# A change to a kernel

A Trainium2 kernel in raw Bass. Each change is traced through the code before it is run; then its result is given, and at the end why.

## The inputs

From the reference program:

~~~python
D_MODEL = 1024
BATCH = 1
SEQ = 256
DEPTH = 2
N_MIXERS = 2
N_RWKV_LAYERS = (DEPTH + 1) // 2
N_GMLP_LAYERS = DEPTH // 2
N_MEM = 256
RWKV_HEAD = 64
RWKV_HEADS = D_MODEL // RWKV_HEAD
LORA_DECAY = 64
LORA_AAA = 64
LORA_GATE = 160
GN_EPS = 64e-5
GMLP_CHUNK = 128
GMLP_WIDTH = 2 * D_MODEL
GMLP_GROUP_DIM = 128
GMLP_GROUPS = GMLP_WIDTH // GMLP_GROUP_DIM
XATTN_HEADS = 4
XATTN_HEAD_DIM = D_MODEL // XATTN_HEADS
D_FF = 2816
RMS_EPS = 1e-6
N_A_LAYERS = DEPTH // 2
N_B_LAYERS = DEPTH - N_A_LAYERS
A_HEADS = 8
A_KEY_DIM = 128
A_VAL_DIM = D_MODEL // A_HEADS
A_FORGET_DIM = A_HEADS * A_KEY_DIM
A_VAL_WIDTH = A_HEADS * A_VAL_DIM
A_IN_WIDTH = 2 * A_FORGET_DIM + 2 * A_VAL_WIDTH
A_CHUNK = 64
B_WINDOWS = (128, 512, 2048)
B_DILATIONS = (1, 4, 16)
B_GROUPS = 3
B_HEADS = 16
B_HEAD_DIM = D_MODEL // B_HEADS
B_QKV_WIDTH = B_GROUPS * B_HEADS * B_HEAD_DIM
B_BLOCK = 128
NUM_BUCKETS = 32
MAX_DISTANCE = 2048
EPS = 1e-6
_drawn_inputs = setup_inputs
def setup_inputs(seed=0):
    out = dict(first_inputs(seed))
    for name, value in second_inputs(seed + 1).items():
        if name != "x":
            out[name + "_2"] = value
    return out
def setup_inputs(seed=0):
    import zlib
    import numpy as np
    out = dict(_drawn_inputs(seed))
    spreads = {}
    factors = {'mem_norm': 4.624,
     'xattn_norm': 7.285,
     'rwkv_w1': 3.633,
     'rwkv_w2': 3.595,
     'rwkv_k_k': 2.846,
     'rwkv_ln_b': 6.795,
     'gmlp_v_norm': 5.664,
     'k_gain_2': 4.108,
     'b_q_gain_2': 3.857}
    for name, (base, spread) in spreads.items():
        noise = np.random.default_rng([zlib.crc32(name.encode()), seed]).standard_normal(out[name].shape)
        drawn = base * np.exp(spread * noise) if base else spread * noise
        out[name] = __import__('jax').numpy.asarray(drawn.astype(out[name].dtype))
    for name, factor in factors.items():
        out[name] = (out[name] * factor).astype(out[name].dtype)
    return out
~~~

## The kernel

This version passes the check below. Parts that the changes do not touch are left out, as marked.

~~~python
from contextlib import ExitStack
import math
import numpy as np
import concourse.bass as bass
from concourse import mybir
F32 = mybir.dt.float32
F32R = mybir.dt.float32r
I32 = mybir.dt.int32
ALU = mybir.AluOpType
ACT = mybir.ActivationFunctionType
AX = mybir.AxisListType
P = 128
T = 256
D = 1024
NC = D // P
F = 2816
FC = F // P
RING = 4
WIDE = FC // 2
EPS = 1e-6
KB = 1024
# ... lines 22 to 24 left out
    def done(self, ins, label):
        ins.then_inc(self.sem, 1)
        self.n += 1
        self.counts[label] = self.n
    def wait(self, eng, label):
        eng.wait_ge(self.sem, self.counts.get(label, 1))
# ... lines 31 to 37 left out
    at, out = 0, {}
# ... lines 39 to 53 left out
HEAD = 64
# ... lines 55 to 71 left out
def column_masks():
    low = (np.arange(P) < CHUNK).astype(np.float32)
    cols = [low, 1 - low, -low, low - 1, np.full(P, EPS), np.full(P, 64e-5), np.ones(P),
            low * HEAD ** -0.5, (1 - low) * HEAD ** -0.5]
# ... lines 76 to 93 left out
def plan(blocks):
    st = []
    for b in blocks:
# ... lines 97 to 99 left out
        elif b == "mem":
            st.append(Stage("mem_kv", 2 * NC, 1, 8))
        elif b == "rwkv":
# ... lines 103 to 106 left out
        elif b.startswith("xattn"):
            st.extend(Stage(f"{b}_{x}", NC, 1, 8) for x in "qo")
        elif b == "gmlp":
            st.append(Stage("gmlp_uv", 4 * NC, 1, 8))
            st.append(Stage("gmlp_o", NC, 2, 8))
        elif b == "hgrn":
            st.extend(Stage(f"hgrn_{x}", NC, 1, 8) for x in "qfigo")
        elif b == "dil":
# ... lines 115 to 131 left out
GAIN_OF = {"ffn0": "ffn1_norm0", "rwkv": "mix_norm0", "xattn0": "xattn_norm0", "ffn1": "ffn2_norm0",
# ... lines 133 to 136 left out
def run(eng, stage, body, between=None):
# ... lines 138 to 147 left out
    elif full == 1:
# ... lines 149 to 153 left out
class Resources:
    def __init__(self, nc, ctx, io, counts):
# ... lines 156 to 190 left out
        self.bank = [ctx.enter_context(nc.psum_tensor(f"bank{b}", [P, 512], F32)) for b in range(8)]
        self.ident, self.ones, self.head_ones = self.mask("identity"), self.mask("ones"), self.mask("head_ones")
# ... lines 193 to 213 left out
        self.pe_done = Steps(sem("mixer_products"), counts.setdefault("mixer_products", {}))
        self.act_done = Steps(sem("mixer_activations"), counts.setdefault("mixer_activations", {}))
        self.dve_done = Steps(sem("mixer_vectors"), counts.setdefault("mixer_vectors", {}))
        self.pool_done = Steps(sem("mixer_pool"), counts.setdefault("mixer_pool", {}))
        self.loads_before = 0
    def at(self, name, offset, shape, dt=F32):
        size = 4 * int(np.prod(shape[1:]))
        assert offset + size <= self.limit, (name, offset, size, self.limit)
        return self.nc.alloc_sbuf_tensor_at(name, shape, dt, offset=self.base + offset)
# ... lines 223 to 229 left out
class Shared:
# ... lines 231 to 253 left out
    def sp_stage(self, sp, st):
# ... lines 255 to 263 left out
        first = 1 if st.base == 0 else 0
        if first:
            body(0, 0)
        if st.iters - first > 1:
            with sp.Fori(first, st.iters) as i:
                body(i, 0)
        elif st.iters > first:
            body(first, 0)
# ... lines 272 to 274 left out
    def pe_slab(self, pe, s, bank, moving, ready=None, chunks=range(NC), first=True, whole=True, spare=3):
        k, q = self.k, s % RING
        pe.wait_ge(k.lo_ready, s + 1)
        pe.wait_ge(k.banks_freed, RING + s + 1 - spare)
        out = bank[:, :T]
        for kc in chunks:
            if ready:
                ready(kc)
            xh, xl = moving(kc)
            wh, wl = (w[:, q, kc * P:(kc + 1) * P] for w in (k.hi, k.lo))
            last = kc == NC - 1
            pe.matmul(out, wh, xh, start=first and kc == 0, stop=False)
            pe.matmul(out, wh, xl, start=False, stop=False)
            mm = pe.matmul(out, wl, xh, start=False, stop=last)
        if whole:
            mm.then_inc(k.slab_used, 1)
# ... lines 291 to 306 left out
    def pe_stage(self, pe, st, moving, ready, between=None, after_first=None):
        k = self.k
        def body(i, after_first=None):
            for q in range(RING):
# ... lines 311 to 317 left out
                for kc in range(st.width):
                    if q < st.per_tile:
                        ready(kg, kc)
                    xh, xl = moving(kg, kc)
                    wh, wl = (w[:, q, kc * P:(kc + 1) * P] for w in (k.hi, k.lo))
                    first, last = kg == kc == 0, kg == st.per_tile - 1 and kc == st.width - 1
                    pe.matmul(out, wh, xh, start=first, stop=False)
                    pe.matmul(out, wh, xl, start=False, stop=False)
                    mm = pe.matmul(out, wl, xh, start=False, stop=last)
# ... lines 327 to 332 left out
        elif after_first:
# ... lines 334 to 428 left out
    def norm(self, eng, e):
# ... lines 430 to 434 left out
        elif e == "act":
# ... lines 436 to 444 left out
    def __init__(self, sh, name, order, nxt, keys_next=False, keys_now=False):
        self.sh, self.k, self.n, self.next_gain = sh, sh.k, order, nxt
# ... lines 447 to 449 left out
        sh, k = self.sh, self.k
        sh.pe_first_stage(pe, self.st_in)
        done = 2 + FC * self.n
# ... lines 453 to 456 left out
        sh, k, st = self.sh, self.k, self.st_in
# ... lines 458 to 476 left out
        sh, k, st = self.sh, self.k, self.st_in
# ... lines 478 to 505 left out
class Memory:
    def __init__(self, sh):
        self.sh, self.k, self.st = sh, sh.k, sh.stage["mem_kv"]
# ... lines 509 to 521 left out
        sh = self.sh
        sh.pe_first_stage(pe, self.st)
    def pe_values(self, pe):
        k = self.k
        for b in range(4):
            pe.wait_ge(k.banks_freed, RING + self.st.base + NC + 2 * b + 2)
            for j in range(4):
                c, half = 2 * b + j // 2, j % 2
                ins = pe.transpose(k.bank[4 + b][:, j * P:(j + 1) * P], self.VT[:, c, half * P:(half + 1) * P], k.ident)
            k.pe_done.done(ins, f"mem.vt{b}")
    def act_start(self, act):
        sh, k = self.sh, self.k
        sh.prep_all(act, "act", self.M, "mem_norm", wait=lambda _: act.wait_ge(k.mem_loaded, 16))
        sh.norm(act, "act")
    def act_finish(self, act):
        sh, k = self.sh, self.k
        sh.act_stage(act, self.st)
        for b in range(4):
            k.pe_done.wait(act, f"mem.vt{b}")
# ... lines 541 to 544 left out
        sh, k = self.sh, self.k
# ... lines 546 to 549 left out
        sh, k = self.sh, self.k
# ... lines 551 to 557 left out
class CrossAttention:
    HEADS, DH = 4, 256
    def __init__(self, sh, name, nxt):
        self.sh, self.k, self.name, self.next_gain = sh, sh.k, name, nxt
# ... lines 562 to 570 left out
    def pe(self, pe):
        sh, k, n = self.sh, self.k, self.name
# ... lines 573 to 586 left out
        def output(h):
            k.act_done.wait(pe, f"{n}.et{h}")
            if h:
                k.dve_done.wait(pe, f"{n}.ol{h - 1}")
# ... lines 591 to 597 left out
        for h in range(self.HEADS):
# ... lines 599 to 605 left out
            for slots in range(2):
                for half in range(2):
                    j = 2 * slots + half
                    ins = pe.transpose(k.bank[6][:, j * P:(j + 1) * P],
                                       self.E[:, h % 2, half, slots * P:(slots + 1) * P], k.ident)
            k.pe_done.done(ins, f"{n}.t{h}")
        output(self.HEADS - 1)
        sh.pe_stage(pe, self.so, lambda kg, kc: (self.Oh[:, kc, :], self.Ol[:, kc, :]),
                    lambda kg, kc: k.dve_done.wait(pe, f"{n}.ol{kc // 2}"))
    def act(self, act):
        sh, k, n = self.sh, self.k, self.name
# ... lines 617 to 639 left out
    def dve(self, dve):
        sh, k, n = self.sh, self.k, self.name
# ... lines 642 to 649 left out
        def low(h):
            k.act_done.wait(dve, f"{n}.oh{h}")
            k.dve_done.done(dve.tensor_tensor(self.Ol[:, 2 * h:2 * h + 2, :].rearrange("p c t -> p (c t)"), k.bank[7][:],
                                              self.Oh[:, 2 * h:2 * h + 2, :].rearrange("p c t -> p (c t)").bitcast(F32),
                                              ALU.subtract), f"{n}.ol{h}")
# ... lines 655 to 668 left out
class GatedMlp:
    G = 16
    def __init__(self, sh, name, nxt):
        self.sh, self.k, self.next_gain = sh, sh.k, nxt
# ... lines 673 to 689 left out
    def pe(self, pe):
        sh, k, G = self.sh, self.k, self.G
# ... lines 692 to 699 left out
        for b in range(8):
            k.dve_done.wait(pe, f"g.vn{2 * b + 1}")
            if b >= 4:
                k.act_done.wait(pe, f"g.vt{b - 4}")
            for j in range(4):
                g, chunk = 2 * b + j // 2, j % 2
                ins = pe.transpose(k.bank[b % 4][:, j * P:(j + 1) * P], self.V[:, g, chunk * P:(chunk + 1) * P], k.ident)
            k.pe_done.done(ins, f"g.vt{b}")
        k.dve_done.wait(pe, "g.ws")
        for b in range(8):
            k.act_done.wait(pe, f"g.vt{b}")
# ... lines 711 to 721 left out
    def act(self, act):
        sh, k, st = self.sh, self.k, self.uv
# ... lines 724 to 739 left out
        for b in range(8):
            k.pe_done.wait(act, f"g.vt{b}")
            out = self.VT[:, 4 * b:4 * b + 4, :].rearrange("p a d -> p (a d)")
            k.act_done.done(act.activation(out, k.bank[b % 4][:], ACT.Copy), f"g.vt{b}")
# ... lines 744 to 748 left out
        sh, k, st = self.sh, self.k, self.uv
# ... lines 750 to 779 left out
        self.sh, self.k, self.next_gain = sh, sh.k, nxt
# ... lines 781 to 795 left out
class Hgrn2:
    H = 8
    def __init__(self, sh, name, nxt):
        self.sh, self.k, self.next_gain = sh, sh.k, nxt
# ... lines 800 to 806 left out
        self.S = k.at("hS", 24 * KB, [P, 2 * self.H, P])
# ... lines 808 to 812 left out
    def pe(self, pe):
        sh, k, H = self.sh, self.k, self.H
# ... lines 815 to 817 left out
        for b in range(4):
# ... lines 819 to 821 left out
            for j in range(4):
                c, half = 2 * b + j // 2, j % 2
                ins = pe.transpose(k.bank[4 + b][:, j * P:(j + 1) * P], self.V[:, c, half * P:(half + 1) * P], k.ident)
            k.pe_done.done(ins, f"h.vt{b}")
        n = 0
        def gram(label, left, right, count):
            nonlocal n
            for b in range(count // 4):
# ... lines 830 to 832 left out
                elif n == 1:
                    k.act_done.wait(pe, f"h.vt{b}")
# ... lines 835 to 851 left out
        last = n - 1
        for b in range(4):
            bank = k.bank[4 + b]
            if b == 0:
                for j in range(4):
                    k.dve_done.wait(pe, f"h.take{last - 1}.{j}")
                for j in range(2):
                    k.dve_done.wait(pe, f"h.take{last}.{j}")
                for j in range(4):
                    k.act_done.wait(pe, f"h.vt{j}")
# ... lines 862 to 881 left out
        sh.pe_stage(pe, sh.stage["hgrn_o"], lambda kg, kc: (self.Oh[:, kc, :], self.Ol[:, kc, :]),
                    lambda kg, kc: k.dve_done.wait(pe, f"h.ol{kc // 2}"))
    def act(self, act):
        sh, k, H = self.sh, self.k, self.H
# ... lines 886 to 913 left out
        for b in range(4):
            k.pe_done.wait(act, f"h.vt{b}")
            dst = self.VT[:, :, 2 * b * P:(2 * b + 2) * P].rearrange("p h (c j) -> p c h j", c=2)
            d(act.activation(dst, k.bank[4 + b][:].rearrange("p (c h j) -> p c h j", c=2, h=2), ACT.Copy), f"h.vt{b}")
# ... lines 918 to 937 left out
    def dve(self, dve):
        sh, k, H, C = self.sh, self.k, self.H, self.C
# ... lines 940 to 1002 left out
        subtract(0, L[0])
        project("g", self.G)
        dve.wait_ge(k.proj_act, NC)
        for n, lv in enumerate(L):
            if n + 1 < len(L):
                subtract(n + 1, L[n + 1])
            multiply(n, lv)
            if n:
                take(n - 1, f"pair{L[n - 1]}")
        n = len(L)
        a = self.LV[(n + 1) % 3]
        k.pe_done.wait(dve, f"h.gram{n - 2}.3")
        ref = self.CUM[:, :, P - 1:P].broadcast_to([P, NC, P])
        k.dve_done.done(dve.tensor_tensor(a[:, :, :P], self.CUM[:, :, :P], ref, ALU.subtract), f"h.d{n + 1}")
        take(n - 1, f"pair{L[-1]}")
        take(n, "identity")
        k.act_done.wait(dve, f"h.el{n + 1}")
        k.dve_done.done(dve.tensor_tensor(a[:, :, P:], a[:, :, P:], self.Q[:, :, P:], ALU.mult), f"h.lvr{n + 1}")
        k.dve_done.done(dve.tensor_tensor(a[:, :, :P], a[:, :, :P], self.K[:, :, :P], ALU.mult), f"h.lv{n + 1}")
        for b in range(2):
            k.pe_done.wait(dve, f"h.gram{n + 1}.{b}")
            ps = k.bank[4 * ((n + 1) % 2) + b][:].rearrange("p (u t) -> p u t", u=4)
            k.dve_done.done(dve.tensor_copy(self.SX[:, 4 * b:4 * b + 4, :], ps), f"h.take{n + 1}.{b}")
        dve.wait_ge(k.proj_act, 2 * NC)
        for b in range(4):
            k.act_done.wait(dve, f"h.y{b}")
            sl = slice(2 * b, 2 * b + 2)
            d(dve.scalar_tensor_tensor(self.Y[:, sl, :], self.Y[:, sl, :], k.v1("a_out_gain", 0), self.G[:, sl, :],
                                       ALU.mult, ALU.mult), f"h.yg{b}")
        k.act_done.wait(dve, "h.ostd")
        k.dve_done.done(dve.reciprocal(self.S8[:], self.S8[:]), "h.or")
        for b in range(5):
            if b < 4:
                k.pe_done.wait(dve, f"h.back{b}")
                sl = slice(2 * b, 2 * b + 2)
                k.dve_done.done(dve.tensor_tensor(self.Y[:, sl, :], self.Y[:, sl, :], k.bank[b][:].rearrange("p (h t) -> p h t", h=2),
                                                  ALU.mult), f"h.o32{b}")
            if b:
                k.act_done.wait(dve, f"h.oh{b - 1}")
                sl = slice(2 * b - 2, 2 * b)
                k.dve_done.done(dve.tensor_tensor(self.Ol[:, sl, :], self.Y[:, sl, :], self.Oh[:, sl, :].bitcast(F32), ALU.subtract),
                                f"h.ol{b - 1}")
        sh.dve_resid(dve, sh.stage["hgrn_o"], 1.0, self.next_gain)
class Dilated:
    ORDER = tuple((x, g) for x in "kqv" for g in range(GROUPS))
    def __init__(self, sh, name, nxt):
        self.sh, self.k, self.next_gain = sh, sh.k, nxt
        k, a = sh.k, sh.k.A0
        nc = k.nc
        self.base = sh.stage["dil_k0"].base
        self.so = sh.stage["dil_o"]
        self.K = [k.at(f"dK{z}", a + 3 * z * KB, [P, GROUPS, T]) for z in range(2)]
        self.RK = k.at("dRK", a + 6 * KB, [P, GROUPS, T])
        self.KSQ = k.at("dKSQ", a + 9 * KB, [P, GROUPS, T])
        self.Q = [k.at(f"dQ{z}", a + (12 + 3 * z) * KB, [P, GROUPS, T]) for z in range(2)]
        self.QSQ = k.at("dQSQ", a + 18 * KB, [P, GROUPS, T])
# ... lines 1059 to 1065 stand in the diff
        self.RR = k.at("dRR", a + 38 * KB, [P, T])
        self.B = [k.at(f"dB{z}", (86 + 6 * z) * KB, [P, 2, GROUPS, T]) for z in range(2)]
        self.BT = k.at("dBT", 98 * KB, [BUCKETS + GROUPS, REACH])
        self.BL = k.at("dBL", 99 * KB + 512, [BUCKETS + GROUPS, 48])
        self.BR = k.at("dBR", 100 * KB, [48, REACH])
        self.PT = k.at("dPT", 102 * KB, [P, 2, 9, P])
        self.Oh = k.at("dOh", 32 * KB, [P, NC, T], F32R)
        self.Ol = k.at("dOl", 111 * KB, [P, NC, T], F32R)
        self.bias = nc.dram_tensor("dil_bias", (48, REACH), F32).ap()
        self.loads = 32 + k.loads_before
        k.loads_before += 32
    def slab(self, c, x, g):
# ... lines 1078 to 1083 stand in the diff
            for x, g in self.ORDER:
                s = self.slab(c, x, g)
                sp.wait_ge(k.lo_ready, s - (RING - 1))
                sh.sp_slab(sp, s % RING, sh.stage[f"dil_{x}{g}"].row + c)
    def pe(self, pe):
        sh, k = self.sh, self.k
        n = sh.split_n["pe"]
        sh.split_n["pe"] += NC
        for c in range(NC):
            for i, (x, g) in enumerate(self.ORDER):
                s = self.slab(c, x, g)
                if x == "q":
                    sh.pe_slab(pe, s, self.bank(s), lambda kc: (k.Hh[:, kc, :], k.Hl[:, kc, :]),
                               (lambda kc: pe.wait_ge(k.h_lo, n + kc + 1)) if c == g == 0 else None)
                else:
                    sh.pe_slab(pe, s, self.bank(s), lambda kc: (k.Kh[:, kc, :], k.Kl[:, kc, :]),
                               (lambda kc: pe.wait_ge(k.kv_lo, kc + 1)) if c == i == 0 else None)
                if c == 0 and i == 0:
                    pe.wait_ge(k.mixer_loads, self.loads)
                    k.pe_done.done(pe.matmul(k.bank[7][:48, :REACH], self.BL[:], self.BT[:], start=True, stop=True), "d.bias")
                if c == 0 and i == 1:
# ... lines 1105 to 1144 stand in the diff
        k.act_done.wait(pe, f"d.ksq{c}")
# ... lines 1146 to 1151 stand in the diff
        k.pe_done.done(ins, f"d.ks{c}")
    def pe_query_sums(self, pe, c):
        k = self.k
        k.act_done.wait(pe, f"d.qsq{c}")
        k.act_done.wait(pe, f"d.rk{c}")
        for half in range(2):
            for g in range(GROUPS):
                o = 2 * (GROUPS * half + g)
                ins = pe.matmul(k.bank[3][:, o:o + 2], self.QSQ[:, g, (1 - half) * P:(2 - half) * P], k.sel[:, 0:2],
                                start=True, stop=True)
        k.pe_done.done(ins, f"d.qs{c}")
    def pe_values(self, pe, c):
        k = self.k
        k.dve_done.wait(pe, f"d.v{c}")
# ... lines 1166 to 1171 stand in the diff
                out = k.bank[7][:, j * P:(j + 1) * P] if j < 4 else k.bank[3][:, (j - 4) * P:(j - 3) * P]
                ins = pe.transpose(out, self.VF[:, g, half * P:(half + 1) * P], k.ident)
        k.pe_done.done(ins, f"d.vt{c}")
# ... lines 1175 to 1180 stand in the diff
            pe.wait_ge(k.rstd_ready, self.sh.norm_n["pe"])
        f, z = slice(e * HEAD, (e + 1) * HEAD), c % 2
        for g in range(GROUPS):
            b, o = 4 + g // 2, (g % 2) * T
            pe.matmul(k.bank[b][:, o:o + T], self.Q[z][f, g, :P], self.K[z][f, g, :], start=True, stop=True)
            ins = pe.matmul(k.bank[6][:, g * P:(g + 1) * P], self.Q[z][f, g, P:], self.K[z][f, g, :P], start=True, stop=True)
        k.pe_done.done(ins, f"d.s{u}")
    def pe_transposes(self, pe, u):
        k = self.k
        k.act_done.wait(pe, f"d.exp{u}")
        for j in range(9):
            ins = pe.transpose(k.bank[4 + j // 4][:, (j % 4) * P:(j % 4 + 1) * P], self.S[:, u % 2, j, :], k.ident)
        k.pe_done.done(ins, f"d.t{u}")
    def pe_output(self, pe, u):
# ... lines 1195 to 1208 stand in the diff
                ins = pe.matmul(out, self.PT[:, e, 3 * half + j, :], self.VT[:, key_half, g, f], start=j == 0, stop=j == n - 1)
        k.pe_done.done(ins, f"d.o{u}")
# ... lines 1211 to 1219 stand in the diff
        d = lambda ins, label: k.act_done.done(ins, label)
        act.dma_start(self.BT[:], k.io["bias_table"]).then_inc(k.mixer_loads, 16)
        act.dma_start(self.BL[:], k.io["bias_rows"]).then_inc(k.mixer_loads, 16)
        for c in range(NC):
            for i, (x, g) in enumerate(self.ORDER):
                s = self.slab(c, x, g)
                sh.act_hi(act, s + RING, s % RING, 8, s // RING + 1)
                if c == 0 and i == 1:
                    k.pe_done.wait(act, "d.bias")
                    d(act.activation(self.BR[:], k.bank[7][:48, :REACH], ACT.Copy), "d.bias")
                    k.act_done.wait(act, "d.bias")
                    act.dma_start(self.bias, self.BR[:]).then_inc(k.mixer_stores, 16)
                    sh.norm(act, "act")
# ... lines 1233 to 1271 stand in the diff
    def act_load(self, act, c):
        k = self.k
        if c >= 2:
            k.dve_done.wait(act, f"d.add{2 * (c - 2) + 1}")
        for e in range(2):
            src = bass.AP(self.bias.tensor, (2 * c + e) * REACH, [[1, P], [16 * REACH, GROUPS], [1, T]])
            act.dma_start(self.B[c % 2][:, e], src).then_inc(k.pair_loaded[c % 2], 16)
    def act_key_scales(self, act, c):
        k = self.k
        k.pe_done.wait(act, f"d.ks{c}")
        eps = k.col(C_EPS)
        k.act_done.done(act.activation(self.RK[:, :2, :].rearrange("p g t -> p (g t)"), k.bank[7][:], ACT.Ln, bias=eps,
                                       scale=1.0 / HEAD), f"d.lk{c}")
        k.act_done.done(act.activation(self.RK[:, 2, :], k.bank[3][:, :T], ACT.Ln, bias=eps, scale=1.0 / HEAD), f"d.lk{c}")
        k.act_done.wait(act, f"d.lk{c}")
        k.act_done.done(act.activation(self.RK[:], self.RK[:], ACT.Exp, scale=-0.5), f"d.rk{c}")
    def act_query_scales(self, act, c):
        k = self.k
        k.pe_done.wait(act, f"d.qs{c}")
        r = self.RQ[:, c % 2].rearrange("p h g e -> p (h g e)")
        k.act_done.done(act.activation(r, k.bank[3][:, :12], ACT.Ln, bias=k.col(C_EPS), scale=1.0 / HEAD), f"d.lq{c}")
        k.act_done.wait(act, f"d.lq{c}")
        k.act_done.done(act.activation(r, r, ACT.Exp, scale=-0.5), f"d.rq{c}")
    def act_values(self, act, c):
        k = self.k
        k.pe_done.wait(act, f"d.vt{c}")
        flat = self.VT[:].rearrange("p h g f -> p (h g f)")
        k.act_done.done(act.activation(flat[:, :512], k.bank[7][:], ACT.Copy), f"d.vt{c}")
        k.act_done.done(act.activation(flat[:, 512:], k.bank[3][:, :T], ACT.Copy), f"d.vt{c}")
    def act_exp(self, act, u):
        k, e = self.k, u % 2
        k.dve_done.wait(act, f"d.nmax{u}")
        for half in range(2):
            s = self.S[:, e, 3 * half:3 + 6 * half, :]
            k.act_done.done(act.activation(s, s, ACT.Exp, bias=self.st[:, 1, e, half:half + 1],
                                           accum_out=self.st[:, 2, e, half:half + 1]), f"d.exp{u}")
    def act_probabilities(self, act, u):
        k = self.k
        k.pe_done.wait(act, f"d.t{u}")
        for b, n in ((0, 4), (1, 4), (2, 1)):
# ... lines 1312 to 1318 stand in the diff
        k = self.k
        k.pe_done.wait(act, f"d.ot{c}")
        k.act_done.done(act.activation(self.out(self.Oh, c), self.turned(), ACT.Copy), f"d.oh{c}")
    def dve(self, dve):
        sh, k = self.sh, self.k
        d = lambda ins, label: k.dve_done.done(ins, label)
        kg, qg = (k.vec[:, COL[n]:COL[n] + GROUPS] for n in ("k_gain", "q_gain"))
        d(dve.scalar_tensor_tensor(self.GG[:], kg, HEAD ** -0.5, qg, ALU.mult, ALU.mult), "d.gg")
        for c in range(NC):
            z = c % 2
            for i, (x, g) in enumerate(self.ORDER):
                s = self.slab(c, x, g)
                if c == 0 and x == "q" and g == 0:
                    k.act_done.wait(dve, "d.rr")
                dve.wait_ge(k.slab_used, s + 1)
                bank = self.bank(s)[:, :T]
                if x == "k":
                    ins = dve.tensor_tensor(self.K[z][:, g, :], bank, k.RKV[:], ALU.mult)
                elif x == "q":
                    ins = dve.tensor_tensor(self.Q[z][:, g, :], bank[:, ::-1], self.RR[:], ALU.mult)
                else:
                    ins = dve.tensor_tensor(self.VF[:, g, :], bank, k.RKV[:], ALU.mult)
                ins.then_inc(k.banks_freed, 1)
                if g == GROUPS - 1:
                    dve.wait_ge(k.banks_freed, RING + s + 1)
                    d(dve.engine_nop(), {"k": f"d.kraw{c}", "q": f"d.qraw{c}", "v": f"d.v{c}"}[x])
# ... lines 1345 to 1366 stand in the diff
    def dve_keys(self, dve, c):
        k = self.k
        k.act_done.wait(dve, f"d.rk{c}")
        for g in range(GROUPS):
            x = self.K[c % 2][:, g, :]
            k.dve_done.done(dve.scalar_tensor_tensor(x, x, self.GG[:, g:g + 1], self.RK[:, g, :], ALU.mult, ALU.mult), f"d.k{c}")
    def dve_bias(self, dve, u):
        k, c, e = self.k, u // 2, u % 2
        dve.wait_ge(k.pair_loaded[c % 2], 32 * (c // 2 + 1))
        k.act_done.wait(dve, f"d.rq{c}")
        k.pe_done.wait(dve, f"d.s{u}")
        s, B, R = self.S[:, e], self.B[c % 2][:, e], self.RQ[:, c % 2]
        for g in range(GROUPS):
            b, o = 4 + g // 2, (g % 2) * T
            k.dve_done.done(dve.scalar_tensor_tensor(
                s[:, 3 + 2 * g:5 + 2 * g, :], k.bank[b][:, o:o + T].rearrange("p (h t) -> p h t", h=2), R[:, 1, g, e:e + 1],
                B[:, g, :].rearrange("p (h t) -> p h t", h=2), ALU.mult, ALU.add), f"d.add{u}")
            k.dve_done.done(dve.scalar_tensor_tensor(s[:, g, :], k.bank[6][:, g * P:(g + 1) * P], R[:, 0, g, e:e + 1],
                                                     B[:, g, P:], ALU.mult, ALU.add), f"d.add{u}")
        k.dve_done.wait(dve, f"d.add{u}")
        for half in range(2):
            k.dve_done.done(dve.tensor_reduce(self.st[:, 0, e, half:half + 1], s[:, 3 * half:3 + 6 * half, :], AX.XY, ALU.max),
                            f"d.max{u}")
        k.dve_done.wait(dve, f"d.max{u}")
        k.dve_done.done(dve.tensor_scalar(self.st[:, 1, e, :], self.st[:, 0, e, :], -1.0, None, ALU.mult), f"d.nmax{u}")
    def dve_normalize(self, dve, u):
        k, e = self.k, u % 2
        k.act_done.wait(dve, f"d.exp{u}")
        k.dve_done.done(dve.reciprocal(self.st[:, 3, e, :], self.st[:, 2, e, :]), f"d.rs{u}")
# ... lines 1396 to 1403 stand in the diff
        k.act_done.wait(dve, f"d.oh{c}")
        k.dve_done.done(dve.tensor_tensor(self.out(self.Ol, c), self.turned(), self.out(self.Oh, c).bitcast(F32), ALU.subtract),
                        f"d.ol{c}")
class Rwkv7:
    DECAY = math.exp(-0.5)
    LEVELS = 5
    def __init__(self, sh, name, nxt):
        self.sh, self.k, self.next_gain = sh, sh.k, nxt
        k = sh.k
        self.st = {x: sh.stage[f"rwkv_{x}"] for x in "rkvo"}
        def big(n, kb, dt=F32):
            return k.at("r" + n, kb * KB, [P, NC, T], dt)
        self.H, self.DX = big("H", 0), big("DX", 8)
        self.split = {"r": (big("Sah", 16, F32R), big("Sal", 24, F32R)), "v": (big("Sbh", 32, F32R), big("Sbl", 40, F32R))}
        self.split["k"] = self.split["r"]
        self.XR, self.XW, self.XA = big("XR", 64), big("XW", 80), big("XA", 48)
        self.XG, self.XK, self.XV = big("XG", 104), big("XK", 56), big("XV", 64)
        self.R, self.K, self.V, self.SIG, self.A, self.G = (big(n, kb) for n, kb in
            (("R", 72), ("K", 80), ("V", 48), ("SIG", 88), ("A", 96), ("G", 56)))
        self.W1 = k.at("rW1", 112 * KB, [P, NC, LORA_W])
        self.A1 = k.at("rA1", 114 * KB, [P, NC, LORA_A])
        self.G1 = k.at("rG1", 96 * KB, [P, NC, LORA_G])
        self.LT = k.at("rLT", 116 * KB, [P, 2, T])
        self.LG = k.at("rLG", 112 * KB, [P, 2, T])
        self.W2 = k.at("rW2", 32 * KB, [P, D])
        self.A2 = k.at("rA2", 36 * KB, [P, D])
        self.G2 = k.at("rG2", 40 * KB, [P, 2, D])
        self.KN, self.TA, self.SQ = big("KN", 104), big("TA", 0), big("SQ", 8)
        self.CS, self.PP, self.BV, self.PI = big("CS", 16), big("PP", 24), big("BV", 64), big("PI", 72)
        self.TOH = k.at("rTOH", 112 * KB, [16, NC, P])
        self.S16 = k.at("rS16", 116 * KB, [16, T])
        self.AR = k.at("rAR", 0, [P, NC, 2, 2, P])
        self.BK = k.at("rBK", 16 * KB, [P, NC, 2, 2, T])
        s = 72
        self.LN = [k.at(f"rLN{z}", (s + 18 * z) * KB, [P, 2, 2, 2, P]) for z in range(2)]
        self.MQ = [k.at(f"rMQ{z}", (s + 18 * z + 4) * KB, [P, 2, 2, 2, P]) for z in range(2)]
        self.D = [k.at(f"rD{z}", (s + 18 * z + 8) * KB, [P, 4, P]) for z in range(2)]
        self.DT = [k.at(f"rDT{z}", (s + 18 * z + 10) * KB, [P, 4, P]) for z in range(2)]
        self.AX = [k.at(f"rAX{z}", (s + 18 * z + 12) * KB, [P, 2, 4, HEAD]) for z in range(2)]
        self.VT = [k.at(f"rVT{z}", (s + 18 * z + 14) * KB, [P, 2, P]) for z in range(2)]
        self.BKT = [k.at(f"rBKT{z}", (s + 18 * z + 15) * KB, [P, 3, 2, P]) for z in range(2)]
        self.E = [k.at(f"rE{lv}", (108 + 2 * lv) * KB, [P, 4, P]) for lv in range(self.LEVELS)]
        self.LOWER = k.at("rLOWER", 118 * KB, [P, self.LEVELS, 64])
        self.PT = k.at("rPT", 119 * KB + 256, [P, NC, 4])
        self.YC, self.YSQ = big("YC", 72), big("YSQ", 80)
        self.TOH2 = k.at("rTOH2", 88 * KB, [16, NC, P])
        self.S16b = k.at("rS16b", 92 * KB, [16, T])
        self.Oh, self.Ol = big("Oh", 96, F32R), big("Ol", 104, F32R)
        self.loads = [k.loads_before + 16 * n for n in (8, 9, 10)]
        k.loads_before += 16 * 10
    def pe(self, pe):
        sh, k, st = self.sh, self.k, self.st
        sh.norm(pe, "pe")
        def project(x, between=None):
            hi, lo = self.split[x]
# ... lines 1459 to 1463 left out
        for x, w, bank, cols, src in (("w", self.W1, 5, slice(0, 64), self.XW), ("a", self.A1, 6, slice(0, 64), self.XA),
                                      ("g", self.G1, 7, slice(0, 128), self.XG), ("h", self.G1, 4, slice(128, 160), self.XG)):
# ... lines 1466 to 1558 left out
        sh.pe_stage(pe, st["o"], lambda kg, kc: (self.Oh[:, kc, :], self.Ol[:, kc, :]),
                    lambda kg, kc: k.dve_done.wait(pe, f"r.ol{kc // 2}"))
# ... lines 1561 to 1564 left out
    def pe_before(self, pe, c):
        k, z, AR, BK = self.k, c % 2, self.AR, self.BK
        def freed(steps, label, first_steps, first_label):
            if c >= 2:
                steps.wait(pe, f"{label}{c - 2}")
            elif c == 1:
# ... lines 1571 to 1591 left out
        def t():
            freed(k.dve_done, "r.u", k.act_done, "r.t1")
            for hf in range(2):
                pe.transpose(k.bank[5][:, hf * P:(hf + 1) * P], AR[:, c, hf, 0, :], k.ident)
                ins = pe.transpose(k.bank[5][:, (2 + hf) * P:(3 + hf) * P], self.V[:, c, hf * P:(hf + 1) * P], k.ident)
            k.pe_done.done(ins, f"r.t1{c}")
            freed(k.dve_done, "r.ht", k.act_done, "r.t2")
            for kind in range(2):
                for hf in range(2):
                    for e in range(2):
                        o = (2 * kind + hf) * P + e * HEAD
                        ins = pe.matmul(k.bank[6][:, o:o + HEAD], BK[:, c, kind, e, hf * P:(hf + 1) * P],
                                        k.ident[:, e * HEAD:(e + 1) * HEAD], start=True, stop=True)
# ... lines 1605 to 1616 left out
    def pe_invert(self, pe, c):
# ... lines 1618 to 1620 left out
        for lv in range(1, self.LEVELS + 1):
# ... lines 1622 to 1633 left out
            def cc(lv=lv, a=a, b=b):
# ... lines 1635 to 1637 left out
                elif c:
# ... lines 1639 to 1720 left out
    def act(self, act):
        sh, k, st = self.sh, self.k, self.st
# ... lines 1723 to 1801 left out
        d(act.activation(self.S16b[:], k.bank[4][:16, :T], ACT.Sqrt, bias=k.cols[:16, C_GN_EPS:C_GN_EPS + 1], scale=1.0 / HEAD), "r.ystd")
# ... lines 1803 to 1829 left out
        for hf, bank in ((0, 7), (1, 2)):
# ... lines 1831 to 1841 left out
    def dve(self, dve):
        sh, k, st = self.sh, self.k, self.st
# ... lines 1844 to 1944 left out
        for b in range(4):
# ... lines 1946 to 1948 left out
            d(dve.scalar_tensor_tensor(halves(self.YC[:, sl, :]), ps, -1.0 / HEAD, self.AR[:, sl, :, 0, :], ALU.mult, ALU.add), f"r.yc{b}")
# ... lines 1950 to 1961 left out
        for b in range(4):
            k.act_done.wait(dve, f"r.oh{b}")
            sl = slice(2 * b, 2 * b + 2)
            d(dve.tensor_tensor(self.Ol[:, sl, :], self.YC[:, sl, :], self.Oh[:, sl, :].bitcast(F32), ALU.subtract), f"r.ol{b}")
# ... lines 1966 to 2017 left out
    def pool(self, pool):
        sh, k, st = self.sh, self.k, self.st
# ... lines 2020 to 2027 left out
        ident4 = bcast(k.ident, 4)
# ... lines 2029 to 2051 left out
    def pool_after(self, pool, c):
# ... lines 2053 to 2055 left out
        k.pool_done.done(pool.tensor_tensor(g, g, bcast(k.ident, 2), ALU.add), f"r.gti{c}")
# ... lines 2057 to 2069 left out
def program(nc, io, blocks, counts):
    with ExitStack() as ctx:
        k = Resources(nc, ctx, io, counts)
        sh = Shared(k, blocks)
        first = GAIN_OF[[b for b in blocks if b != "mem"][0]]
        st0 = sh.stages[0]
        memory = Memory(sh) if "mem" in blocks else None
        sh.memory = memory
# ... lines 2078 to 2081 left out
        def _(sp):
# ... lines 2083 to 2087 left out
            for st in sh.stages:
# ... lines 2089 to 2092 left out
                elif not (st.name.startswith("dil_") and st.name != "dil_o"):
# ... lines 2094 to 2104 left out
        def _(act):
# ... lines 2106 to 2112 left out
            for c in range(NC):
                act.wait_ge(k.x_loaded[c // (NC // 2)], 16)
                sh.prep(act, "act", k.X, first, c, split=first not in UNSPLIT)
                if c % 2 and not prelude_mem:
                    sh.act_hi(act, c // 2, c // 2, st0.width, 0)
            sh.prepped("act", split=first not in UNSPLIT)
# ... lines 2119 to 2121 left out
        def _(dve):
# ... lines 2123 to 2132 left out
            for c in range(NC):
                dve.wait_ge(k.x_loaded[c // (NC // 2)], 16)
                sh.prep(dve, "dve", k.X, first, c, split=first not in UNSPLIT)
                if c % 2 and not prelude_mem:
                    sh.dve_lo(dve, c // 2, c // 2, st0.width)
            sh.prepped("dve", split=first not in UNSPLIT)
# ... lines 2139 to 2157 left out
def lay_out(a, blocks):
# ... lines 2159 to 2199 left out
    for st in plan(blocks)[0]:
        if st.name.startswith("ffn_in"):
            w8.append(slabs(ffn[int(st.name[-1])][0], 8, gate_up))
        elif st.name.startswith("ffn_out"):
# ... lines 2204 to 2209 left out
def extra_layout(out, a):
# ... lines 2211 to 2221 left out
    feature = np.arange(D) // HEAD
# ... lines 2223 to 2236 left out
~~~

## The check

Each version is built for the chip and then run in the instruction-level simulator with its race detector on. The run must end, and the outputs must be finite and agree with the reference within bounds. A version can fail by a data race, a semaphore race, a deadlock, NaN or inf, wrong values, a read of memory that it has not written, or a refusal by the build. The simulator fills memory that was never written with NaN and refuses most reads of bytes that still belong to an earlier tile.

## Change 1, to the kernel above

~~~diff
--- before.py
+++ after.py
@@ -1059,7 +1059,7 @@
         self.VF = k.at("dVF", a + 21 * KB, [P, GROUPS, T])
         self.VT = k.at("dVT", a + 24 * KB, [P, 2, GROUPS, P])
         self.S = k.at("dS", a + 27 * KB, [P, 2, 9, P])
-        self.OS = k.at("dOS", a + 36 * KB, [P, 2, P])
+        self.OS = [k.at(f"dOS{z}", a + (36 + 3 * z) * KB, [P, 2, P]) for z in range(2)]
         self.st = k.at("dst", a + 37 * KB, [P, 4, 2, 2])
         self.RQ = k.at("dRQ", a + 37 * KB + 64, [P, 2, 2, GROUPS, 2])
         self.GG = k.at("dGG", a + 37 * KB + 192, [P, GROUPS])
@@ -1078,6 +1078,8 @@
         return self.base + 9 * c + self.ORDER.index((x, g))
     def bank(self, s):
         return self.k.bank[(s - self.base) % 3]
+    def bank_o(self, u):
+        return self.k.bank[3 if u < 2 * NC - 1 else 4]
     def sp(self, sp):
         sh, k = self.sh, self.k
         for c in range(NC):
@@ -1105,40 +1107,43 @@
                     sh.norm(pe, "pe")
                 if c and i == 0:
                     self.pe_values(pe, c - 1)
-                    self.pe_scores(pe, 2 * c - 2)
-                if c >= 2 and i == 1:
+                    self.pe_transposes(pe, 2 * c - 2)
+                if c and i == 1:
+                    self.pe_scores(pe, 2 * c - 1)
+                if c and i == 2:
+                    self.pe_output(pe, 2 * c - 2)
+                if i == 3:
+                    self.pe_key_sums(pe, c)
+                if c and i == 4:
+                    self.pe_transposes(pe, 2 * c - 1)
+                if c >= 2 and i == 5:
                     self.pe_heads(pe, c - 2)
-                if c and i == 3:
-                    self.pe_transposes(pe, 2 * c - 2)
-                if c and i == 4:
-                    self.pe_output(pe, 2 * c - 2)
-                    self.pe_scores(pe, 2 * c - 1)
-                if i == 5:
-                    self.pe_key_sums(pe, c)
+                if i == 6:
+                    self.pe_query_sums(pe, c)
+                    self.pe_scores(pe, 2 * c)
                 if c and i == 7:
-                    self.pe_transposes(pe, 2 * c - 1)
-                if i == 7:
-                    self.pe_query_sums(pe, c)
-                if c and i == 8:
                     self.pe_output(pe, 2 * c - 1)
         moving = lambda kc: (self.Oh[:, kc, :], self.Ol[:, kc, :])
         ready = lambda kc: k.dve_done.wait(pe, f"d.ol{kc}")
         s, last = self.so.base, NC - 1
         self.pe_values(pe, last)
-        self.pe_scores(pe, 2 * last)
-        for m in range(2):
-            sh.pe_slab(pe, s + m, k.bank[m], moving, ready, chunks=range(last - 1), whole=False)
+        self.pe_transposes(pe, 2 * last)
+        sh.pe_slab(pe, s, k.bank[0], moving, ready, chunks=range(last - 1), whole=False)
+        self.pe_scores(pe, 2 * last + 1)
+        sh.pe_slab(pe, s + 1, k.bank[1], moving, chunks=range(last - 1), whole=False)
+        self.pe_output(pe, 2 * last)
         self.pe_heads(pe, last - 1)
-        self.pe_transposes(pe, 2 * last)
-        self.pe_output(pe, 2 * last)
-        self.pe_scores(pe, 2 * last + 1)
         sh.pe_slab(pe, s + 2, k.bank[2], moving, chunks=range(last - 1), whole=False)
+        k.dve_done.wait(pe, f"d.o{2 * last}")
+        sh.pe_slab(pe, s + 3, k.bank[3], moving, chunks=range(last - 1), whole=False, spare=RING)
         self.pe_transposes(pe, 2 * last + 1)
+        for m in range(4):
+            sh.pe_slab(pe, s + m, k.bank[m], moving, ready, chunks=range(last - 1, last), first=False, whole=False, spare=RING)
         self.pe_output(pe, 2 * last + 1)
         self.pe_heads(pe, last)
-        for m in range(3):
-            sh.pe_slab(pe, s + m, k.bank[m], moving, ready, chunks=range(last - 1, NC), first=False)
-        for m in range(3, NC):
+        for m in range(4):
+            sh.pe_slab(pe, s + m, k.bank[m], moving, ready, chunks=range(last, NC), first=False, spare=RING)
+        for m in range(4, NC):
             sh.pe_slab(pe, s + m, k.bank[m % RING], moving, spare=RING)
     def pe_key_sums(self, pe, c):
         k = self.k
@@ -1146,6 +1151,8 @@
         k.act_done.wait(pe, f"d.vt{c - 1}" if c else "d.bias")
         if c:
             k.dve_done.wait(pe, f"d.o{2 * c - 2}")
+        if c >= 3:
+            k.dve_done.wait(pe, f"d.ol{c - 3}")
         for g in range(GROUPS):
             out = k.bank[7][:, g * T:(g + 1) * T] if g < 2 else k.bank[3][:, :T]
             ins = pe.matmul(out, k.head_ones, self.KSQ[:, g, :], start=True, stop=True)
@@ -1166,6 +1173,8 @@
         k.act_done.wait(pe, f"d.rq{c}")
         if c:
             k.dve_done.wait(pe, f"d.o{2 * c - 1}")
+        if c >= 2:
+            k.dve_done.wait(pe, f"d.ol{c - 2}")
         for half in range(2):
             for g in range(GROUPS):
                 j = GROUPS * half + g
@@ -1175,6 +1184,7 @@
     def pe_scores(self, pe, u):
         k, c, e = self.k, u // 2, u % 2
         k.dve_done.wait(pe, f"d.k{c}")
+        k.dve_done.wait(pe, f"d.qraw{c}")
         if u:
             k.act_done.wait(pe, f"d.pt{u - 1}")
         else:
@@ -1195,14 +1205,11 @@
         k, c, e = self.k, u // 2, u % 2
         k.act_done.wait(pe, f"d.vt{c}")
         k.act_done.wait(pe, f"d.pt{u}")
-        if e:
-            k.act_done.wait(pe, f"d.rq{c + 1}" if c + 1 < NC else f"d.vt{c}")
-            k.dve_done.wait(pe, f"d.o{u - 1}")
-        elif c:
-            k.dve_done.wait(pe, f"d.ol{c - 1}")
+        if e and c + 1 < NC:
+            k.act_done.wait(pe, f"d.rq{c + 1}")
         f = slice(e * HEAD, (e + 1) * HEAD)
         for half in range(2):
-            out = k.bank[3][:, half * HEAD:(half + 1) * HEAD]
+            out = self.bank_o(u)[:, half * HEAD:(half + 1) * HEAD]
             n = GROUPS * (half + 1)
             for j in range(n):
                 g, key_half = (j, 0) if half == 0 else (j // 2, j % 2)
@@ -1211,9 +1218,11 @@
     def pe_heads(self, pe, c):
         k = self.k
         k.dve_done.wait(pe, f"d.o{2 * c + 1}")
-        k.act_done.wait(pe, f"d.vt{min(c + 1, NC - 1)}")
+        k.act_done.wait(pe, f"d.rk{c + 2}" if c + 2 < NC else f"d.vt{NC - 1}")
+        if c == NC - 1:
+            k.dve_done.wait(pe, f"d.ol{c - 1}")
         for half in range(2):
-            ins = pe.transpose(k.bank[3][:, half * P:(half + 1) * P], self.OS[:, half, :], k.ident)
+            ins = pe.transpose(k.bank[7][:, half * P:(half + 1) * P], self.OS[c % 2][:, half, :], k.ident)
         k.pe_done.done(ins, f"d.ot{c}")
     def act(self, act):
         sh, k = self.sh, self.k
@@ -1233,39 +1242,37 @@
                     act.preload_act_table_set("natural_log_exp_and_others")
                     act.wait_ge(k.rstd_ready, sh.norm_n["act"])
                     d(act.activation(self.RR[:], k.R[:, ::-1], ACT.Copy), "d.rr")
-                if c == 0 and i == 4:
+                if c == 0 and i == 3:
                     act.wait_ge(k.mixer_stores, 16)
                     self.act_load(act, 0)
-                    self.act_load(act, 1)
                 if c and i == 0:
+                    self.act_probabilities(act, 2 * c - 2)
                     self.act_values(act, c - 1)
-                if c and i == 1:
-                    self.act_exp(act, 2 * c - 2)
-                if c >= 2 and i == 2:
-                    self.act_heads(act, c - 2)
-                if i == 3:
+                if i == 2:
                     k.dve_done.wait(act, f"d.kraw{c}")
                     d(act.activation(self.KSQ[:], self.K[c % 2][:], ACT.Square), f"d.ksq{c}")
-                if c and i == 3:
-                    self.act_probabilities(act, 2 * c - 2)
-                if c and i == 5:
+                if c and i == 2:
                     self.act_exp(act, 2 * c - 1)
-                if c and i == 5 and c + 1 < NC:
+                if i == 3:
+                    self.act_key_scales(act, c)
+                if i == 3 and c + 1 < NC:
                     self.act_load(act, c + 1)
-                if i == 6:
+                if c and i == 4:
+                    self.act_probabilities(act, 2 * c - 1)
+                if i == 5:
                     k.dve_done.wait(act, f"d.qraw{c}")
                     d(act.activation(self.QSQ[:], self.Q[c % 2][:], ACT.Square), f"d.qsq{c}")
-                    self.act_key_scales(act, c)
-                if c and i == 7:
-                    self.act_probabilities(act, 2 * c - 1)
-                if i == 8:
+                if c >= 2 and i == 5:
+                    self.act_heads(act, c - 2)
+                if i == 6:
                     self.act_query_scales(act, c)
+                if i == 7:
+                    self.act_exp(act, 2 * c)
         last = NC - 1
+        self.act_probabilities(act, 2 * last)
         self.act_values(act, last)
-        self.act_exp(act, 2 * last)
+        self.act_exp(act, 2 * last + 1)
         self.act_heads(act, last - 1)
-        self.act_probabilities(act, 2 * last)
-        self.act_exp(act, 2 * last + 1)
         self.act_probabilities(act, 2 * last + 1)
         self.act_heads(act, last)
         sh.act_resid(act, self.so, self.next_gain)
@@ -1312,7 +1319,7 @@
             k.act_done.done(act.activation(self.PT[:, u % 2, 4 * b:4 * b + n, :],
                                            k.bank[4 + b][:, :n * P].rearrange("p (a t) -> p a t", a=n), ACT.Copy), f"d.pt{u}")
     def turned(self):
-        return self.k.bank[3][:, :T].rearrange("p (h t) -> p h t", h=2)[:, :, ::-1]
+        return self.k.bank[7][:, :T].rearrange("p (h t) -> p h t", h=2)[:, :, ::-1]
     def out(self, t, c):
         return t[:, c, :].rearrange("p (h t) -> p h t", h=2)
     def act_heads(self, act, c):
@@ -1345,22 +1352,22 @@
                 sh.dve_lo(dve, s + RING, s % RING, 8)
                 if c == 0 and i == 1:
                     sh.norm(dve, "dve")
-                if c and i == 0:
-                    self.dve_bias(dve, 2 * c - 2)
-                if c >= 2 and i == 2:
+                if c and i == 1:
+                    self.dve_bias(dve, 2 * c - 1)
+                if c and i == 2:
+                    self.dve_normalize(dve, 2 * c - 2)
+                if i == 4:
+                    self.dve_keys(dve, c)
+                if i == 6:
+                    self.dve_bias(dve, 2 * c)
+                if c >= 2 and i == 6:
                     self.dve_heads(dve, c - 2)
-                if c and i == 4:
-                    self.dve_normalize(dve, 2 * c - 2)
-                    self.dve_bias(dve, 2 * c - 1)
-                if i == 7:
-                    self.dve_keys(dve, c)
-                if c and i == 8:
+                if c and i == 7:
                     self.dve_normalize(dve, 2 * c - 1)
         last = NC - 1
-        self.dve_bias(dve, 2 * last)
+        self.dve_bias(dve, 2 * last + 1)
+        self.dve_normalize(dve, 2 * last)
         self.dve_heads(dve, last - 1)
-        self.dve_normalize(dve, 2 * last)
-        self.dve_bias(dve, 2 * last + 1)
         self.dve_normalize(dve, 2 * last + 1)
         self.dve_heads(dve, last)
         sh.dve_resid(dve, self.so, 1.0, self.next_gain)
@@ -1396,8 +1403,8 @@
         k.dve_done.wait(dve, f"d.rs{u}")
         k.pe_done.wait(dve, f"d.o{u}")
         for half in range(2):
-            k.dve_done.done(dve.tensor_scalar(self.OS[:, half, e * HEAD:(e + 1) * HEAD],
-                                              k.bank[3][:, half * HEAD:(half + 1) * HEAD],
+            k.dve_done.done(dve.tensor_scalar(self.OS[u // 2 % 2][:, half, e * HEAD:(e + 1) * HEAD],
+                                              self.bank_o(u)[:, half * HEAD:(half + 1) * HEAD],
                                               self.st[:, 3, e, half:half + 1], None, ALU.mult), f"d.o{u}")
     def dve_heads(self, dve, c):
         k = self.k
~~~

### Trace

1. Hunks in order.
- `OS` becomes two 1 KiB tensors, at a+36 KB and a+39 KB.
- `bank_o(u)`: bank 3, but bank 4 for u=15.
- PE schedule per pair c and step i is reordered. The epilogue starts four output slabs (banks 0-3) early, in three passes over chunks.
- `pe_key_sums` and `pe_values` gain `d.ol` waits; `pe_scores` gains `d.qraw`.
- `pe_output` drops its `d.o{u-1}` and `d.ol{c-1}` waits and uses `bank_o`.
- `pe_heads` and `turned` move from bank 3 to bank 7, with new waits.
- ACT and DVE schedules are reordered to match; `dve_normalize` uses the two-slot `OS` and `bank_o`.

2. Space. `[P, 2, P]` fp32 is 1024 bytes per partition. `RR` is at a+38 KB, 256·4 = 1 KiB, so it ends at a+39 KB where `OS[1]` starts; `st`, `RQ`, `GG` lie in a+37 KB. `OS[1]` ends at a+40 KB. The next printed buffer above is `B[0]` at 86 KB, clear of it if `A0` ≤ 46 KB. The value of `A0` is left out. This remains an open risk, not a finding.

3. Schedule for c=3.
- PE: (3,0) values 2, transposes 4; (3,1) scores 5; (3,2) output 4; (3,3) key sums 3; (3,4) transposes 5; (3,5) heads 1; (3,6) query sums 3, scores 6; (3,7) output 5.
- ACT: 0 pt4, vt2; 2 ksq3, exp5; 3 rk3, load 4; 4 pt5; 5 qsq3, heads 1; 6 rq3; 7 exp6.
- DVE: 1 bias 5; 2 normalize 4; 4 keys 3; 6 bias 6, heads 1; 7 normalize 5.

4. Does any wait form a cycle? bias 5 needs s5 (PE 3,1), which needs pt4 (ACT 3,0), t4 (PE 3,0), exp4 (ACT 2,7), nmax4 (DVE 2,6). normalize 4 needs o4 (PE 3,2), which needs vt2 and pt4. Key sums 3 needs ksq3 (ACT step 2, after `d.kraw3`, which DVE signals before its extras) and o4 (DVE step 2). rk3 follows; keys 3 follows rk3. exp5, t5, pt5 run at steps 2, 4, 4. Scores 6 needs k3, qraw3, pt5, all from step 5 or earlier. bias 6 needs rq3 and s6, neither needing DVE step 6. heads 1 needs o3 (DVE 2,7) and rk3; its `oh` arrives at ACT step 5, before DVE step 6. Every edge goes to an earlier step, or forward within one step.

5. Does slab back-pressure close a cycle? `pe_slab` waits `RING + s + 1 - spare`, the evacuation of s-3, and `lo_ready` from DVE step s-4. PE may thus run three steps ahead of DVE extras. No extra needs an extra later than its own step, so no cycle closes here. The bodies of `act_hi` and `dve_lo` are left out.

6. Bank 3 for c=3. values 2 waits `d.rq2` and `d.o3`; output 4 waits `d.vt2`; key sums 3 waits `d.o4`; query sums 3 waits `d.rk3`; output 5 waits `d.rq{c + 1}` = rq3 (c=2 there); values 3 waits `d.o5`. Each label's count is that of its last increment, so both halves are covered. The removed waits in `pe_output` are accounted for: o4 comes through key sums 3, and heads no longer use the bank.

7. Bank 7. values 2 waits `d.ol0`; key sums 3 waits `d.vt2`; heads 1 waits `d.rk3`, issued after both Ln reads of the key sums; values 3 waits `d.ol1`. Between heads 1's two readers, DVE waits `d.oh1`, so ACT and DVE do not read the bank together. The Trainium skill's PSUM page makes even two reads collide, and that wait covers it. First trips: values 0 and 1 and key sums 0-2 have no conflicting heads before them. heads 0 comes at (2,5), and values 2 waits `d.ol0`.

8. Banks 4-6. Scores u waits pt(u-1); transposes u waits exp u, which follows the last bias read through nmax u. Closed. Bank 4 in output 15: its transposed probabilities are read under pt15, which output 15 waits on.

9. Is `OS` overwritten early? normalize 4 writes `OS[0]`; its previous reader, heads 0, is PE (2,5), ahead of output 4 at (3,2). The Trainium skill's tensor-engine page says matmuls complete in program order, so `d.o4` from PE covers that read. Last: normalize 14 writes `OS[1]`, read by heads 5 at (7,5), before output 14. heads 6 reads `OS[0]`, meanwhile untouched.

10. Other single and double buffers.
- `VT`: act_values 2 at (3,0) follows PE vt2, later than output 3 at (2,7).
- `PT[u%2]`: pt4 follows t4, later than output 2 at (2,2).
- `S[u%2]`: bias 6 waits s6, after transposes 4.
- `K`/`Q` slot c%2: evacuated under `slab_used` at (c,0) on, after scores 2c-3 at (c-1,1).
- `RK`: rk3 follows key sums, which waited o4, later than keys 2.
- `RQ[1]` for c=3: rq3 follows qraw3, later than bias 3 at DVE (2,1).
- `st`: exp6 writes the sum after nmax6, later than normalize 4.

11. Scores now run just after Q is written: scores 6 at (3,6) needs Q of steps 3-5. `d.k3` comes at DVE step 4, too early to prove the third group; the added `d.qraw{c}` closes that.

12. `B` loads: load 4 waits `d.add5`, DVE (3,1), the last reader of `B[0]` for c=2. For c=0, load 0 follows `mixer_stores` 16 at step 3, and load 1 follows rk0. The wait `32 * (c // 2 + 1)` meets no later load, since load 2 waits add1.

13. Start of the stage: key sums 0 moves to step 3. It waits `d.bias` and ksq0, hence kraw0 on DVE after the step-1 norm there, and ACT's own norm precedes ksq0. `preload_act_table_set` comes at step 1, ahead of the Ln at step 3. The norm body is left out.

14. Epilogue. Slabs 72-74 (relative to base) go to banks 0-2, last used by 69-71; spare 3 gives exactly those evacuations. Slab 75 uses bank 3 after `d.o14`, spare 4 giving evacuation of 71. Nothing later uses bank 3 until its residual: output 15 is in bank 4, heads in bank 7.

15. Accumulation: `start=first and kc == 0` fires only in the first pass, chunks 0-5; then chunk 6, then chunk 7 with stop and `slab_used`, in order m=0..3. Bits clear per bank, and other groups run in other banks. Inputs: ol0-5 are waited in slab 0, ol6 in pass two, ol7 in pass three; slabs 4-7 follow.

16. Epilogue waits: scores 15 needs pt14 (ACT first). ACT then does vt7, exp15 (bias 15 is DVE first), heads 6 (PE after output 14), pt15, heads 7. DVE: bias 15, normalize 14, heads 6, normalize 15, heads 7. heads 7 on PE waits o15, vt7 and ol6, so bank 7 is free. No cycle.

17. No fault was found. The riskiest access is heads writing bank 7 between key sums and the next values, closed by `d.rk{c + 2}` and `d.ol{c - 2}`. What remains open is the unseen `A0` under `OS[1]`. A pass is forecast.

Verdict before the run: it passes the check (chance of passing: 83 in 100).

### Result

The version passed the check. It also gave the right result on a Trainium2 chip.

## Why change 1 passed

A near version failed with a data race:

~~~text
RaceCondition: Single-core race (core 0)
WRITE(dOS_176) without proper synchronization with prior op READ(dOS_176) which is PE instruction #18831, but this WRITE is only synchronized with PE instructions through #18830.
Prior Instruction I-20437 :  PE Matmult wait:S[mixer_activations]>=410 out=[dt.float32@bank7_set:[[512, 128], [1, 128]]] in=[dt.float32@masks_set:[[1920, 128], [1, 128]], dt.float32@dOS_176_set:[[256, 128], [1, 128]]] start_tensor_calc=True stop_tensor_calc=True is_transpose=True tile_size=(128, 128) tile_position=(0, 0) 
[cut]
~~~

From that version to this one:

~~~diff
--- before.py
+++ after.py
@@ -1060,5 +1060,5 @@
         self.VT = k.at("dVT", a + 24 * KB, [P, 2, GROUPS, P])
         self.S = k.at("dS", a + 27 * KB, [P, 2, 9, P])
-        self.OS = k.at("dOS", a + 36 * KB, [P, 2, P])
+        self.OS = [k.at(f"dOS{z}", a + (36 + 3 * z) * KB, [P, 2, P]) for z in range(2)]
         self.st = k.at("dst", a + 37 * KB, [P, 4, 2, 2])
         self.RQ = k.at("dRQ", a + 37 * KB + 64, [P, 2, 2, GROUPS, 2])
@@ -1136,12 +1136,12 @@
         sh.pe_slab(pe, s + 2, k.bank[2], moving, chunks=range(last - 1), whole=False)
         k.dve_done.wait(pe, f"d.o{2 * last}")
-        sh.pe_slab(pe, s + 3, k.bank[3], moving, chunks=range(last - 1), whole=False)
+        sh.pe_slab(pe, s + 3, k.bank[3], moving, chunks=range(last - 1), whole=False, spare=RING)
         self.pe_transposes(pe, 2 * last + 1)
         for m in range(4):
-            sh.pe_slab(pe, s + m, k.bank[m], moving, ready, chunks=range(last - 1, last), first=False, whole=False)
+            sh.pe_slab(pe, s + m, k.bank[m], moving, ready, chunks=range(last - 1, last), first=False, whole=False, spare=RING)
         self.pe_output(pe, 2 * last + 1)
         self.pe_heads(pe, last)
         for m in range(4):
-            sh.pe_slab(pe, s + m, k.bank[m], moving, ready, chunks=range(last, NC), first=False)
+            sh.pe_slab(pe, s + m, k.bank[m], moving, ready, chunks=range(last, NC), first=False, spare=RING)
         for m in range(4, NC):
             sh.pe_slab(pe, s + m, k.bank[m % RING], moving, spare=RING)
@@ -1223,5 +1223,5 @@
             k.dve_done.wait(pe, f"d.ol{c - 1}")
         for half in range(2):
-            ins = pe.transpose(k.bank[7][:, half * P:(half + 1) * P], self.OS[:, half, :], k.ident)
+            ins = pe.transpose(k.bank[7][:, half * P:(half + 1) * P], self.OS[c % 2][:, half, :], k.ident)
         k.pe_done.done(ins, f"d.ot{c}")
     def act(self, act):
@@ -1404,5 +1404,5 @@
         k.pe_done.wait(dve, f"d.o{u}")
         for half in range(2):
-            k.dve_done.done(dve.tensor_scalar(self.OS[:, half, e * HEAD:(e + 1) * HEAD],
+            k.dve_done.done(dve.tensor_scalar(self.OS[u // 2 % 2][:, half, e * HEAD:(e + 1) * HEAD],
                                               self.bank_o(u)[:, half * HEAD:(half + 1) * HEAD],
                                               self.st[:, 3, e, half:half + 1], None, ALU.mult), f"d.o{u}")
~~~

The weakest place is the attention-head buffer in the epilogue. PE issues `self.pe_output(pe, 2 * last)` and directly after it `self.pe_heads(pe, last - 1)`. `dve_normalize` for u=14 waits on `d.o14` from PE, and nothing makes it wait for the transposes of heads 6. Heads 6 waits on `d.o13` and `d.vt7`, neither of which follows normalize 14.

With `self.OS[u // 2 % 2]`, u=14 writes `OS[1]` (7 % 2), while heads 6 reads `OS[0]`. The last earlier reader of `OS[1]`, heads 5, stands on PE before output 14. The Trainium skill's TensorE page has matmuls complete in program order, so `d.o14` covers it.

The near version had one `OS`. Its message names a PE transpose reading `dOS_176` into `bank7`, #18831, with the write ordered only through #18830. That fits the last matmul of output 14 followed by the first transpose of heads 6; the message does not name the writing instruction, but only `dve_normalize` writes `OS`, and normalize 14 is the one call that waits for an output directly followed on PE by heads that do not wait for that call (heads 7, directly after output 15, waits for normalize 15 through `d.o15`). Inside the loop the single `OS` is no race but loses data: normalize 2c-2 at step 2 overwrites the first half of pair c-2 before heads c-2 reads it at step 5, and `d.rk{c}` orders that read after the write. The near version contains this too; the message shown does not report it.

The other differing lines matter too: without `spare=RING`, slab 75 would wait for the evacuation of slab 72, whose `slab_used` comes later on PE, a hang by the code; the near version has these lines too, but the message shown is the race.

The trace in hindsight. The forecast was right. Step 9 decided it: normalize 14 writes `OS[1]`, and "heads 6 reads `OS[0]`, meanwhile untouched", which is exactly the pair the near version lacked. Step 14 also closed the `spare` count: slab 75 waits for slab 71's evacuation. Step 17 ranks bank 7 as riskiest, though the near run broke at `OS`. Step 2 rested on the left-out `A0`; the result settles in the simulator and the chip run that `OS[1]` at a+39 KB harms nothing. Steps 5 and 13 rested on left-out bodies of `act_hi`, `dve_lo` and `norm`.

To carry over. When a reordering lets a consumer of one pair run after the producer of the next pair may start, check that the producer's wait covers that consumer's read, or that the two use different slots; do this separately for the epilogue, whose order and waits differ from the loop's.
